# A change to a kernel

A Trainium2 kernel in raw Bass. Each change is traced through the code before it is run; then its result is given, and at the end why.

## The inputs

From the reference program:

~~~python
D_MODEL = 1024
BATCH = 1
SEQ = 512
DEPTH = 1
CTX_LEN = 256
GRID_W = 64
HEAD_DIM = 128
N_Q_HEADS = D_MODEL // HEAD_DIM
N_KV_HEADS = N_Q_HEADS // 4
GQA_GROUP = N_Q_HEADS // N_KV_HEADS
ROPE_AXIS_DIM = HEAD_DIM // 2
ROPE_THETA = 10000.0
Q_BLOCK = 128
CONV_DIM = D_MODEL
CONV_WIDTH = 31
PEER_HEADS = 8
PEER_N_KEYS = 128
PEER_EXPERTS = PEER_N_KEYS * PEER_N_KEYS
PEER_TOPK = 16
PEER_KEY_DIM = 256
PEER_HALF = PEER_KEY_DIM // 2
PEER_CHUNK = 128
N_MOD = 6
EPS = 1e-6
Q_W = N_Q_HEADS * HEAD_DIM
KV_W = N_KV_HEADS * HEAD_DIM
IN_SPLITS = (Q_W, Q_W + KV_W, Q_W + 2 * KV_W, Q_W + 2 * KV_W + 2 * CONV_DIM, Q_W + 2 * KV_W + 2 * CONV_DIM + D_MODEL)
IN_W = IN_SPLITS[-1] + D_MODEL
N_MIXERS = 4
HEAD_DIM_2 = 64
N_Q_HEADS_2 = D_MODEL // HEAD_DIM_2
N_KV_HEADS_2 = 4
GQA_GROUP_2 = N_Q_HEADS_2 // N_KV_HEADS_2
ATTN_Q_DIM = N_Q_HEADS_2 * HEAD_DIM_2
ATTN_KV_DIM = N_KV_HEADS_2 * HEAD_DIM_2
ATTN_IN_DIM = ATTN_Q_DIM + 2 * ATTN_KV_DIM
SWA_WINDOW = 128
def setup_inputs(seed=0):
    out = dict(first_inputs(seed))
    for name, value in second_inputs(seed + 1).items():
        if name != "x":
            out[name + "_2"] = value
    return out
def setup_inputs(seed=0):
    import zlib
    import numpy as np
    out = dict(_drawn_inputs(seed))
    spreads = {}
    factors = {'ctx': 4.949,
     'b_mod': 3.969,
     'norm1_g': 2.966,
     'q_norm_g': 8.0,
     'k_norm_g': 8.0,
     'conv_b': 8.0,
     'conv_ln_g': 3.062,
     'conv_ln_b': 8.0,
     'norm_mix_2': 5.83,
     'norm_ffn_2': 4.054,
     'swa_sinks_2': 30.808}
    for name, (base, spread) in spreads.items():
        noise = np.random.default_rng([zlib.crc32(name.encode()), seed]).standard_normal(out[name].shape)
        drawn = base * np.exp(spread * noise) if base else spread * noise
        out[name] = __import__('jax').numpy.asarray(drawn.astype(out[name].dtype))
    for name, factor in factors.items():
        out[name] = (out[name] * factor).astype(out[name].dtype)
    return out
~~~

## The kernel

This version passes the check below. Parts that the changes do not touch are left out, as marked.

~~~python
from contextlib import ExitStack
import concourse.bass as bass
from concourse import mybir
F32 = mybir.dt.float32
F32R = mybir.dt.float32r
BF16 = mybir.dt.bfloat16
U32 = mybir.dt.uint32
ACT = mybir.ActivationFunctionType
ALU = mybir.AluOpType
AX = mybir.AxisListType
P = 128
D = 1024
KT = D // P
T = 512
TT = T // P
CTX = 256
# ... lines 17 to 19 left out
TAPS = 31
PAD = TAPS // 2
GW = T + 2 * PAD
HP = 16
PH = HP // 2
TOPK = 16
NK = 128
# ... lines 27 to 30 left out
MOD_N = 6 * KT
RAW_SLOTS = 4
MOD1 = 2 * KT
MOD2A = 3 * KT
MOD_RING = RAW_SLOTS
U = MOD1
# ... lines 37 to 51 left out
RAW = RAW_SLOTS
SPLIT = 2
BANKS = 4
SWB = (0, 2, 3, 1)
ZEROS = 32
ATT = NH * TT
DT = TT - 1
# ... lines 59 to 64 left out
SMALL = {}
_at = 0
for _name, _n in (("b_mod", MOD_N), ("norm1", KT), ("norm2", KT), ("final1", KT), ("conv_w", KT * TAPS),
                  ("conv_b", KT), ("ln_g", KT), ("ln_b", KT), ("q_g", 1), ("k_g", 1), ("mix", KT), ("ffn", KT),
                  ("final2", KT), ("c", 2 * KT), ("sinks", NH2), ("slopes", NH2), ("ident", P), ("ones", P),
                  ("perm", P), ("iota", P), ("zero", 1)):
    SMALL[_name] = (_at, _n)
    _at += _n
SMALL_N = _at
ARENA = 20736
A_G = 0
A_CONV = A_G + KT * GW
A_K = A_CONV + KT * T
A_V = A_K + NKV * S1
A_Q = A_V + ST * 2 * P
A_TMP = A_Q + NH * T
A_X = A_TMP + T
# ... lines 82 to 88 stand in the diff
A_ROT = A_QN + 2 * T
A_VF = A_ROT + 2 * T
A_P = A_X
A_PT = A_P + TT * S1
A_M = A_X
A_MOD2 = A_K
A_FOLD = A_MOD2 + RAW_SLOTS * D
A_GATE = A_G
A_XEND = A_X + 4608
assert A_XEND <= ARENA
A_S = 0
A_V1 = 8192
# ... lines 101 to 109 left out
assert A_FOLD + 8 * P <= A_KEYS and A_KEYS + HP * P <= 16384 and A_GE + 4 * T <= ARENA
# ... lines 111 to 113 left out
assert A_VROW + VS * D <= A_QK and A_CW + 2 * PICKS <= ARENA
# ... lines 115 to 122 left out
assert A_R1 >= A_PT2 + 2 * 512
def build(nc, panels, mod2_d, small, xT_d, ctxT_d, rope_d, keys_d, dist_d, w_d, ge_d, out):
    with ExitStack() as ctx:
# ... lines 126 to 130 left out
        raw = sb("raw", [P, RAW, D])
# ... lines 132 to 138 left out
        mod = sb("mod", [P, MOD_N, 2])
# ... lines 140 to 142 left out
        c_act = sb("c_act", [P, KT, 2])
# ... lines 144 to 148 left out
        ar = sb("ar", [P, ARENA])
        ps = ctx.enter_context(nc.psum_tensor("ps", [P, 8, T], F32))
        def area(at, *dims):
            n = 1
            for d in dims:
                n *= d
            v = ar[:, at:at + n]
            if len(dims) == 2:
                v = v.rearrange("p (a b) -> p a b", a=dims[0])
            elif len(dims) == 3:
                v = v.rearrange("p (a b c) -> p a b c", a=dims[0], b=dims[1])
            return v
        def col(name, i=0, n=1):
            at = SMALL[name][0] + i
            return sm[:, at:at + n]
        ident, ones, perm = col("ident", 0, P), col("ones", 0, P), col("perm", 0, P)
        f32 = lambda ap: ap.bitcast(F32)
        def sems(names):
            return [sem(n) for n in names.split()]
        landed = [sem(f"landed{i}") for i in range(RAW)]
        hi_ready = sem("hi_ready")
        lo_ready = sem("lo_ready")
        used = sem("used")
        bank_done = sem("bank_done")
        bank_free = sem("bank_free")
        small_in, x_in, ctx_in, rope_in, keys_in, dist_in, out_written = sems(
# ... lines 175 to 181 stand in the diff
        gate_ready, pair_done, co_mul = sems("gate_ready pair_done co_mul")
        pad_ready = sem("pad_ready")
        tap_done = [sem(f"tap{t}_done") for t in range(KT)]
        ksq, kstat, krt, krstd, kn, krot, kcos, ksin, k_done = sems("ksq kstat krt krstd kn krot kcos ksin k_done")
        qn_ready, qsq, qstat, qrt, qrec, qscale = sems("qn_ready qsq qstat qrt qrec qscale")
        v_feat_ready, v_turned, v_done = sems("v_feat_ready v_turned v_done")
        sc_ready, top_ready, mx_ready, p_ready, rs_ready, pn_ready, pt_ready, pt_done, pv_ready, ohi_ready, o_ready = sems(
            "sc_ready top_ready mx_ready p_ready rs_ready pn_ready pt_ready pt_done pv_ready ohi_ready o_ready")
        cv_sum, cv_mu, cv_xc, cv_sq, cv_used, cv_rt, cv_rstd, cv_t, cv_act, cv_hi, cv_ready = sems(
            "cv_sum cv_mu cv_xc cv_sq cv_used cv_rt cv_rstd cv_t cv_act cv_hi cv_ready")
        mhi_ready, m_ready = sems("mhi_ready m_ready")
        qk_ready, s_ready, s_done, soft_d, soft_e, picks, pick_ready = sems(
            "qk_ready s_ready s_done soft_d soft_e picks pick_ready")
        zeros_ready, zero_out = sems("zeros_ready zero_out")
# ... lines 196 to 198 left out
        cw_ready, v_added = sems("cw_ready v_added")
        ge_out = [sem(f"ge_out{i}") for i in range(4)]
        wg_in = [sem(f"wg_in{i}") for i in range(4)]
        z_ready, zhi_ready, zlo_ready, y_done, y1_ready, fold_g, fold_s = sems("z_ready zhi_ready zlo_ready y_done y1_ready fold_g fold_s")
        v2_feat, v2_turned, v2_done = sems("v2_feat v2_turned v2_done")
        sc2, bias2, mx2, nmx2, e2, snk2, den2, rec2, pn2, pt2, ptc2, pv2, ohi2, o2 = sems(
            "sc2 bias2 mx2 nmx2 e2 snk2 den2 rec2 pn2 pt2 ptc2 pv2 ohi2 o2")
        gs_ready, up_ready, act_done, dhi_ready, dlo_ready, y2_done, out_done = sems("gs_ready up_ready act_done dhi_ready dlo_ready y2_done out_done")
        g_pad = area(A_G, KT, GW)
        conv = area(A_CONV, KT, T)
        kT = area(A_K, NKV, S1)
        v_tok = area(A_V, ST, 2 * P)
        qT = area(A_Q, NH, T)
        v_feat = area(A_VF, NKV, S1)
# ... lines 213 to 225 stand in the diff
        cos, sin = area(A_COS, T), area(A_SIN, T)
        q_n = area(A_QN, 2, T)
        q_rot = area(A_ROT, 2, T)
        prob = area(A_P, TT, S1)
        probT = area(A_PT, 2, ST, P)
        merged = area(A_M, KT, T)
        scores = area(A_S, 64, NK)
        v1, i1 = area(A_V1, 64, TOPK), area(A_I1, 64, TOPK)
        best = area(A_BS, 32, TOPK)
        ij = area(A_IJ, 2, 32 * TOPK)
        keys = area(A_KEYS, HP, P)
        q_key = area(A_QK, 2, T)
# ... lines 238 to 260 left out
        ROUNDS = 1 + (MOD_RING - MOD1) // RAW
        block = ctx.enter_context(nc.Block())
        @block.sync
        def _(sp):
            sp.dma_start(sm[:, :], small).then_inc(small_in, 16)
            def load(g, u):
                sp.dma_start(raw[:, u, :], panels[g]).then_inc(landed[u], 16)
            def load_dyn(i, g0, u):
                sp.wait_ge(lo_ready, i * 4 + (g0 + u - RAW + 1 - U))
                send(i, g0, u)
            def send(i, g0, u):
                sp.dma_start(raw[:, (g0 + u) % RAW, :],
                             panels[bass.ds(i * 4 + (g0 + u), 1)].rearrange("a p n -> (a p) n")).then_inc(landed[(g0 + u) % RAW], 16)
            for u in range(RAW):
                load(u, u)
            def load_mod(h):
                at = slice(MOD_RING + h * RAW, MOD_RING + (h + 1) * RAW)
                sp.dma_start(mod_panels[:, h * RAW:(h + 1) * RAW, :], panels[at].rearrange("a p n -> p a n")).then_inc(mod_in[h], 16)
# ... lines 279 to 283 left out
            for u in range(RAW):
                sp.wait_ge(used, u + 1)
                load(U + u, u)
            with sp.Fori(0, (KV - U - RAW) // 4) as i:
                for u in range(4):
                    load_dyn(i, U + RAW, u)
            for u in range(RAW):
# ... lines 291 to 293 left out
            with sp.Fori(1, (AO + RAW - KV) // 4) as i:
# ... lines 295 to 297 left out
            for n in range(ZEROS):
                rows_ = slice(n * NK // ZEROS, (n + 1) * NK // ZEROS)
                sp.dma_start(w_d[rows_, :, 0:ND].rearrange("i j t -> j i t"),
                             rstd[:, 0:ND].unsqueeze(1).to_broadcast([P, NK // ZEROS, ND])).then_inc(zero_out, 16)
            with sp.Fori((AO + RAW - KV) // 4, (GC + RAW - KV) // 4) as i:
# ... lines 303 to 307 left out
            for n in range(RAW):
                load_mod2(n, n)
            def next_mod2(pair):
                sp.wait_ge(folds2, (pair - 1) * KT)
                for n in range(2 * pair, 2 * pair + 2):
                    load_mod2(n, n % RAW)
            pair_at = {3: 2, 4: 3, 8: 4, 9: 5, 11: 6, 12: 7, 13: 8, 14: 9, 19: 10, 20: 11, 21: 12, 22: 13, 23: 14, 24: 15}
            for n in range(2 * KT + 4):
                load_dyn(0, GC + RAW + n, 0)
# ... lines 317 to 357 left out
        def _(pe):
            def panel(g, u, bank, hi, lo, free, ready=None, each=None):
                pe.wait_ge(lo_ready, g + (1 - U))
                pe.wait_ge(bank_free, free)
                for k in range(KT):
# ... lines 363 to 366 left out
                    pe.matmul(bank, w_h, hi[:, k, :], start=(k == 0), stop=False)
                    pe.matmul(bank, w_h, lo[:, k, :], start=False, stop=False)
                    last = pe.matmul(bank, w_l, hi[:, k, :], start=False, stop=(k == KT - 1))
                    if k == KT - 1:
                        last.then_inc(used, 1)
                    if each:
                        each(k)
            def two_panels(g, hi, lo, free, ready):
                def tile(u, k):
                    if k == 0:
                        pe.wait_ge(lo_ready, g + u + (1 - U))
                        pe.wait_ge(bank_free, free + u)
# ... lines 379 to 384 left out
                    last = pe.matmul(ps[:, u, :], w_l, hi[:, k, :], start=False, stop=(k == KT - 1))
                    if k == KT - 1:
                        last.then_inc(used, 1)
# ... lines 388 to 392 left out
            def strips(first, count, hi, lo, after=None, ready=None, banks=(0, 1, 2, 3), two=False):
# ... lines 394 to 404 left out
                if count > 4:
                    with pe.Fori(1, count // 4) as i:
                        four(i)
            def norm_stat(n, k, src_width=T, bank=4):
                pe.wait_ge(sq_ready, n * KT + k + 1)
                pe.matmul(ps[:, bank, 0:src_width], ones, sq[:, k % 2, 0:src_width], start=(k == 0),
                          stop=(k == KT - 1)).then_inc(sq_used, 1)
            def norm_stats(n, src_width=T, bank=4):
                for k in range(KT):
                    norm_stat(n, k, src_width, bank)
            def norm_total(n, acc, bank=4):
                pe.wait_ge(sq_used, n * KT + KT - 1)
                pe.matmul(ps[:, bank, :], ones, acc, start=True, stop=False)
# ... lines 418 to 435 stand in the diff
                pe.wait_ge(landed[n], 16)
# ... lines 437 to 456 stand in the diff
                    pe.wait_ge(rt_ready, 1)
                pe.matmul(ps[:, 4, 0:CTX], ones, sq_ctx[:, k, :], start=(k == 0), stop=(k == KT - 1)).then_inc(sq_used, 1)
            for n in range(2 * KT):
                if n == 0:
                    two_panels(U, a_hi, a_lo, r_of(U) + 1, (h_ready, 0))
                elif n > 1:
                    panel(U + n, n, ps[:, n % 4, :], a_hi, a_lo, r_of(U) + n + 1)
                if n == 1:
                    for k in range(KT):
                        ctx_stats(k)
            def split3(bank, wu, k, hi, lo, first, last):
                w_h = whi[:, wu % SPLIT, k * P:(k + 1) * P]
                w_l = wlo[:, wu % SPLIT, k * P:(k + 1) * P]
                pe.matmul(bank, w_h, hi, start=first, stop=False)
                pe.matmul(bank, w_h, lo, start=False, stop=False)
                return pe.matmul(bank, w_l, hi, start=False, stop=last)
            def head_stats(n, slot, width=T):
# ... lines 474 to 476 left out
                pe.matmul(ps[:, 4, 0:width], ones, sq[:, slot, 0:width], start=True, stop=True).then_inc(kstat, 1)
# ... lines 478 to 482 left out
            def kv_panel(u):
                g = KV + u
                pe.wait_ge(lo_ready, g + (1 - U))
                pe.wait_ge(bank_free, r_of(g) + 1)
                for k in range(KT):
                    split3(ps[:, u, :], u, k, a_hi[:, k, :], a_lo[:, k, :], k == 0, k == KT - 1)
                for k in range(KT):
                    if u == 0:
                        pe.wait_ge(h_ready, KT + k + 1)
                    last = split3(ps[:, 6 + u // 2, u % 2 * CTX:(u % 2 + 1) * CTX], u, k, b_hi[:, k, 0:CTX], b_lo[:, k, 0:CTX], k == 0, k == KT - 1)
                last.then_inc(used, 1)
# ... lines 494 to 497 left out
            def q_stats(h):
# ... lines 499 to 501 left out
                for t in range(TT):
                    last = pe.matmul(ps[:, 4, h * TT + t:h * TT + t + 1], sq[:, h % 2, t * P:(t + 1) * P], ones[:, 0:1], start=True, stop=True)
                last.then_inc(qstat, 1)
            def turn_values(u):
# ... lines 506 to 510 left out
                for s in range(ST):
                    last = pe.transpose(ps[:, 6 + s // 3, (s % 3) * P:(s % 3 + 1) * P],
                                        v_feat[:, u, s * P:(s + 1) * P], ident)
                last.then_inc(v_turned, 1)
# ... lines 515 to 539 left out
            def att_scores(n):
# ... lines 541 to 546 left out
                else:
                    pe.wait_ge(bank_free, r_of(AO) + 2 * n + 2)
# ... lines 549 to 551 left out
            def att_step(n):
                i, hu, t = n // (2 * TT), n // TT % 2, n % TT
                pe.wait_ge(pn_ready, n + 1)
                for j in range(ST):
                    last = pe.transpose(ps[:, 4 + j // 3, (j % 3) * P:(j % 3 + 1) * P], prob[:, t, j * P:(j + 1) * P], ident)
                last.then_inc(pt_ready, 1)
# ... lines 558 to 562 left out
                for j in range(ST):
                    last = pe.matmul(ps[:, 6 + hu, t * P:(t + 1) * P], v_tok[:, j, hu * P:(hu + 1) * P], probT[:, t % 2, j, :],
                                     start=(j == 0), stop=(j == ST - 1))
                last.then_inc(pv_ready, 1)
# ... lines 567 to 583 left out
            for k in range(KT):
                last = pe.matmul(ps[:, 4, :], ones, conv[:, k, :], start=(k == 0), stop=(k == KT - 1))
            last.then_inc(cv_sum, 1)
            gate_panel(1)
            gate_panel(2)
            for k in range(KT):
                pe.wait_ge(cv_sq, k + 1)
                pe.matmul(ps[:, 5, :], ones, sq[:, k % 2, :], start=(k == 0), stop=(k == KT - 1)).then_inc(cv_used, 1)
            for k in range(3, KT):
                gate_panel(k)
            def mod2_sums(q):
                pe.wait_ge(folds2, (q + 1) * 2 * KT)
                for n in range(4 * q, 4 * q + 4):
                    pe.matmul(ps[:, mod2_bank(n), n:n + 1], fold2[:, n % 8, :], ones[:, 0:1], start=True, stop=True).then_inc(summed2, 1)
# ... lines 598 to 607 left out
            pe.wait_ge(mod_done, 4)
            mod2_sums(6)
            def key_scores(i, u):
                if isinstance(i, int) and u == 3:
                    mod2_sums(7)
                for v in ((u - 1,) if 0 < u < 4 else (3,) if u == 4 else ()):
# ... lines 614 to 618 left out
                    elif v == 3:
                        pe.wait_ge(mod_done, 7)
                    for t in range(TT):
                        last = pe.matmul(ps[:, 4 + v, t * P:(t + 1) * P], q_key[:, v % 2, t * P:(t + 1) * P],
                                         keys[:, bass.ds(i * 4 + v, 1), :], start=True, stop=True)
                    last.then_inc(s_ready, 1)
            strips(WQ, HP, b_hi, b_lo, key_scores, (h_ready, 2 * KT), two=True)
            strips(EU, NK, b_hi, b_lo)
            pe.wait_ge(bank_free, r_of(EU) + NK + 4)
            def rows(g, u, n, split, hi, lo, first=False, last=False, cols=T, rest=None, slot=None):
                pe.wait_ge(lo_ready, g + (1 - U))
                pe.wait_ge(split, n + 1)
                at = u if slot is None else slot
                for d in range(KT):
                    w_h = whi[:, u % SPLIT, d * P:(d + 1) * P]
                    w_l = wlo[:, u % SPLIT, d * P:(d + 1) * P]
                    pe.matmul(ps[:, d, 0:cols], w_h, hi[:, at, 0:cols], start=first, stop=False)
                    pe.matmul(ps[:, d, 0:cols], w_h, lo[:, at, 0:cols], start=False, stop=False)
                    end = pe.matmul(ps[:, d, 0:cols], w_l, hi[:, at, 0:cols], start=False, stop=last)
                    if rest:
                        end = rest(d)
                    if d == KT - 1:
                        end.then_inc(used, 1)
                    elif last:
                        end.then_inc(bank_done, 1)
            def sparse_rows(d):
                if d == 0:
                    pe.wait_ge(v_added, PICKS)
                return pe.transpose(ps[:, d, ND:T], y_rows[:, d * P:(d + 1) * P], ident)
# ... lines 648 to 652 left out
            for u in range(4):
                n = NK - 4 + u
                last = n == NK - 1
                rows(EV + n, u, n, zlo_ready, a_hi, a_lo, last=last, cols=ND, rest=sparse_rows if last else None, slot=z_slot(n))
            pe.wait_ge(y_done, 2)
            for u in range(4):
                first = u == 0
                panel(SW + u, u, ps[:, SWB[u], :], a_hi, a_lo, r_of(SW) + u + 1, (h_ready, 3 * KT) if first else None,
                      (lambda k: norm_stat(3, k, bank=1)) if first else None)
                if u == 2:
                    pe.wait_ge(rt_ready, 4)
            for u in range(2):
                pe.wait_ge(v2_feat, u + 1)
                for s in range(TT):
                    last = pe.transpose(ps[:, 4 + u, s * P:(s + 1) * P], v2_feat_sb[:, u, s * P:(s + 1) * P], ident)
                last.then_inc(v2_turned, 1)
            def total_of_4(i, u):
                if isinstance(i, int) and i == u == 0:
                    norm_total(4, rstd1, bank=6)
            strips(SW + 4, 8, a_hi, a_lo, total_of_4, banks=SWB)
            pe.wait_ge(bank_free, r_of(SO) + 4)
            pe.wait_ge(v2_done, 2)
            groups = [(b, kt, half) for b in range(TT) for kt in range(2) for half in range(2)]
            def swa_scores(n):
                b, kt, half = groups[n]
                rows_ = slice(half * HD2, (half + 1) * HD2)
                if n >= 2:
                    pe.wait_ge(bias2, 4 * (n - 1))
                for r in range(4):
                    dst = ps[:, 2 * (n % 2) + r // 2, (r % 2) * 256 + (P if b == 0 else 0):(r % 2) * 256 + 256]
                    last = pe.matmul(dst, q2[rows_, kt * 4 + r, b * P:(b + 1) * P],
                                     k2[rows_, kt, max(b - 1, 0) * P:(b + 1) * P], start=True, stop=True)
                last.then_inc(sc2, 1)
            def swa_turn(n):
                b, kt, half = groups[n]
# ... lines 688 to 691 left out
                for s in tiles:
                    for r in range(4):
                        last = pe.transpose(ps[:, 4 + s, r * P:(r + 1) * P], s2[:, n % 3, r * 256 + s * P:r * 256 + (s + 1) * P], ident)
                last.then_inc(pt2, 1)
            def swa_values(n):
                b, kt, half = groups[n]
# ... lines 698 to 701 left out
                else:
                    pe.wait_ge(rt_ready, 5)
                rows_ = slice(half * HD2, (half + 1) * HD2)
                kv = 2 * kt + half
                for s in tiles:
                    last = pe.matmul(ps[rows_, 6 + n % 2, :], v2[:, b - 1 + s, kv * HD2:(kv + 1) * HD2], p2T[:, s, :],
                                     start=(s == tiles[0]), stop=(s == 1))
                last.then_inc(pv2, 1)
# ... lines 710 to 722 left out
            pe.wait_ge(bank_free, r_of(DN) + 4)
# ... lines 724 to 728 left out
            for u in range(FT % 4):
                n = FT - FT % 4 + u
                rows(DN + n, u, n, dlo_ready, b_hi, b_lo, last=n == FT - 1)
# ... lines 732 to 734 left out
        def _(act):
            def hi(g, u, i=None):
                act.wait_ge(landed[u % RAW], (g // 4 + ROUNDS) * 16 if i is None else i)
                act.wait_ge(used, g - SPLIT + 1)
                act.activation(whi[:, u % SPLIT, :], raw[:, u % RAW, :], ACT.Copy).then_inc(hi_ready, 1)
            def hi_next(i, first, u):
                hi(i * 4 + (first + u + 1), first + u + 1, (i + ((first + u + 1) // 4 + ROUNDS)) * 16)
            def step(i, first, u):
                hi_next(i, first, u)
                act.wait_ge(used, i * 4 + (first + u + 1))
            def norm_sq_tile(n, k, src, width=T):
                if n or k >= 2:
                    act.wait_ge(sq_used, n * KT + k - 1)
                act.activation(sq[:, k % 2, 0:width], src[:, k, 0:width], ACT.Square).then_inc(sq_ready, 1)
# ... lines 749 to 752 left out
            def norm_root(n, rt, bank=4):
                act.wait_ge(sq_used, (n + 1) * KT)
                act.activation(rt, ps[:, bank, :], ACT.Sqrt, bias=EPS, scale=1.0 / D).then_inc(rt_ready, 1)
            def norm_sq(n, src, width=T, rt=rstd[:, :], tiles=range(KT), made=None):
                for k in tiles:
                    if made:
                        act.wait_ge(made, k + 1)
                    norm_sq_tile(n, k, src, width)
                act.wait_ge(sq_used, (n + 1) * KT)
                act.activation(rt, ps[:, 4, 0:width], ACT.Sqrt, bias=EPS, scale=1.0 / D).then_inc(rt_ready, 1)
            def norm_hi_tile(n, k, dst, shift):
                act.wait_ge(nt_ready, n * KT + k + 1)
                act.activation(dst[:, k, :], nt[:, k % 2, :], ACT.Identity, bias=shift(k)).then_inc(nhi_ready, 1)
            def norm_hi(n, dst, shift):
                for k in range(KT):
                    norm_hi_tile(n, k, dst, shift)
            act.wait_ge(small_in, 16)
# ... lines 770 to 784 stand in the diff
                act.wait_ge(landed[u], (U // 4 + ROUNDS) * 16)
                act.activation(whi[:, u, :], raw[:, u, :], ACT.Copy).then_inc(hi_ready, 1)
            for k in range(KT):
                norm_hi_tile(0, k, a_hi, lambda k: mod[:, k, 0:1])
                if k == 1:
                    row_copy(3)
            act.wait_ge(ctx_in, 16)
            for k in range(KT):
                act.activation(sq_ctx[:, k, :], x_ctx[:, k, :], ACT.Square).then_inc(sq_ready, 1)
            act.wait_ge(used, U + 1)
            hi_next(0, U, 1)
            act.wait_ge(used, U + 2)
            act.activation(sq[:, 0, :], ps[:, 1, :], ACT.Sigmoid).then_inc(gate_ready, 1)
            act.wait_ge(sq_used, 2 * KT)
            act.activation(rstd_c, ps[:, 4, 0:CTX], ACT.Sqrt, bias=EPS, scale=1.0 / D).then_inc(rt_ready, 1)
            def gates(first, count, bank_of):
                with act.Fori(0, count // 4) as i:
# ... lines 802 to 805 left out
            for n in range(2, 2 * KT):
# ... lines 807 to 809 left out
                if n >= KT:
                    k = n - KT
                    act.wait_ge(nt_ready, KT + k + 1)
                    act.activation(b_hi[:, k, 0:CTX], nt[:, k % 2, 0:CTX], ACT.Identity, bias=mod[:, k, 1:2]).then_inc(nhi_ready, 1)
            def head_sq(n, slot, src, width=T):
                act.activation(sq[:, slot, 0:width], src, ACT.Square).then_inc(ksq, 1)
# ... lines 816 to 823 left out
            act.wait_ge(used, KV + 1)
            head_sq(0, 0, ps[:, 0, :])
            hi_next(0, KV, 2)
            act.wait_ge(used, KV + 2)
# ... lines 828 to 835 left out
            for h in range(NH):
# ... lines 837 to 839 left out
                act.activation(q_n[:, h % 2, :], ps[:, h % 4, :], ACT.Copy, scale=col("q_g")).then_inc(qn_ready, 1)
# ... lines 841 to 847 left out
                act.wait_ge(bank_free, BANKS + r_of(Q) + h)
                act.sem_inc(bank_free, 1)
# ... lines 850 to 864 left out
            def att_norm(n):
                t = n % TT
                act.wait_ge(rs_ready, n + 1)
                act.activation(prob[:, t, :], prob[:, t, :], ACT.Copy, scale=tiny[:, 12 + t:13 + t]).then_inc(pn_ready, 1)
            def att_out(m, h, hu):
                act.wait_ge(pv_ready, (m + 1) * TT)
                act.activation(b_hi[:, h, :], ps[:, 6 + hu, :], ACT.Copy).then_inc(ohi_ready, 1)
            def att_step(n):
# ... lines 873 to 878 left out
                act.activation(probT[:, t % 2, :, :].rearrange("p (a s) n -> p a s n", a=2),
                               ps[:, 4:6, 0:3 * P].rearrange("p a (s n) -> p a s n", n=P), ACT.Copy).then_inc(pt_done, 1)
# ... lines 881 to 893 left out
            def gate_step(k, panel_=True, gate=True):
                if panel_:
                    hi_next(k // 4, GC, k % 4)
                if gate:
                    act.wait_ge(used, GC + k + 1)
                    act.wait_ge(cv_sum, 1)
                    act.activation(gate_c[:, k, :], ps[:, k % 4, :], ACT.Sigmoid).then_inc(bank_free, 1)
            def conv_act(k):
# ... lines 902 to 906 left out
                act.activation(b_hi[:, k, :], sq[:, k % 2, :], ACT.Copy).then_inc(cv_hi, 1)
# ... lines 908 to 935 left out
            def merged_hi(k):
                act.wait_ge(pair_done, KT + k + 1)
                act.activation(a_hi[:, k, :], merged[:, k, :], ACT.Copy).then_inc(mhi_ready, 1)
# ... lines 939 to 943 left out
            def only_panels(first, count):
                with act.Fori(0, count // 4) as i:
# ... lines 946 to 958 left out
            norm_hi(2, b_hi, lambda k: mod[:, 3 * KT + k, 0:1])
            def key_queries(n):
# ... lines 961 to 963 left out
                act.wait_ge(used, WQ + n + 1)
                act.activation(q_key[:, u % 2, :], ps[:, u, :], ACT.Copy).then_inc(bank_free, 1)
                act.wait_ge(bank_free, 4 + r_of(WQ) + n + 1)
                act.sem_inc(qk_ready, 1)
            def gelu(i, u):
                hi_next(i, EU, u)
                act.wait_ge(used, i * 4 + (EU + u + 1))
                if not isinstance(i, int) or i:
                    act.wait_ge(ge_out[u], i * 16)
                act.activation(ge_slot[:, u, :], ps[:, u, :], ACT.Gelu).then_inc(bank_free, 1)
                act.wait_ge(bank_free, i * 4 + (4 + r_of(EU) + u + 1))
                act.dma_start(ge_d[bass.ds(i * 4 + u, 1)].rearrange("a p n -> (a p) n"), ge_slot[:, u, :]).then_inc(ge_out[u], 16)
            def soft_exp(h):
                act.wait_ge(soft_d, h + 1)
                rows_ = best[:, h * TT:(h + 1) * TT, :]
                act.activation(rows_, rows_, ACT.Exp).then_inc(soft_e, 1)
            exp_after = [at - 2 for at in TOPS_AT]
# ... lines 981 to 993 left out
            def z_hi(i, u):
                n = i * 4 + u
                act.wait_ge(z_ready, n + 1)
                if not isinstance(n, int) or n >= 4:
                    act.wait_ge(used, n + (EV - 4 + 1))
                act.activation(a_hi[:, z_slot(n) if isinstance(n, int) else u % 4, 0:ND], z[:, u % 2, 0:ND], ACT.Copy).then_inc(zhi_ready, 1)
# ... lines 1000 to 1014 left out
            for k in range(KT):
                act.wait_ge(y_done, k + 1)
                act.wait_ge(used, SW if k == KT - 1 else SW - 1)
                act.activation(a_hi[:, k, :], x[:, k, :], ACT.Copy, scale=gain3[:, k:k + 1]).then_inc(nhi_ready, 1)
# ... lines 1019 to 1023 left out
            act.activation(rstd[:, :], ps[:, 1, :], ACT.Sqrt, bias=EPS * EPS, scale=1.0 / D).then_inc(rt_ready, 1)
# ... lines 1025 to 1034 left out
            groups = [(b, kt, half) for b in range(TT) for kt in range(2) for half in range(2)]
# ... lines 1036 to 1042 left out
            def swa_out(n):
                b, kt, half = groups[n]
                act.wait_ge(pt2, n + 1)
                if b == 0:
                    act.activation(p2T[:, 1, :], ps[:, 5, :], ACT.Copy).then_inc(ptc2, 1)
                else:
                    act.activation(p2T[:, :, :], ps[:, 4:6, :], ACT.Copy).then_inc(ptc2, 1)
            def swa_hi(n):
                b, kt, half = groups[n]
                act.wait_ge(pv2, n + 1)
                rows_ = slice(half * HD2, (half + 1) * HD2)
                act.activation(b_hi[rows_, kt * 4:kt * 4 + 4, b * P:(b + 1) * P],
                               ps[rows_, 6 + n % 2, :].rearrange("p (r t) -> p r t", r=4), ACT.Copy).then_inc(ohi2, 1)
# ... lines 1056 to 1063 left out
            def wide_hi(k):
                act.wait_ge(x_ready, KT + k + 1)
                act.activation(a_hi[:, k, :], x[:, k, :], ACT.Copy, scale=col("ffn", k)).then_inc(nhi_ready, 1)
# ... lines 1067 to 1085 left out
            def hid_hi(i, u):
                n = i * 4 + u
                if not isinstance(n, int) or n >= 4:
                    act.wait_ge(used, n + (DN - 4 + 1))
                act.activation(b_hi[:, u % 4, :], hid[:, bass.ds(n, 1), :] if not isinstance(n, int) else hid[:, n, :],
                               ACT.Copy).then_inc(dhi_ready, 1)
# ... lines 1092 to 1104 left out
        def _(dve):
            def lo(g, u):
                dve.wait_ge(hi_ready, g + (1 - U))
                dve.tensor_tensor(wlo[:, u % SPLIT, :], raw[:, u % RAW, :], f32(whi[:, u % SPLIT, :]), ALU.subtract).then_inc(lo_ready, 1)
            def lo_next(i, first, u):
                lo(i * 4 + (first + u + 1), u + 1)
            def done(i, first, u):
                dve.wait_ge(used, i * 4 + (first + u + 1))
            def step(i, first, u):
                lo_next(i, first, u)
                dve.wait_ge(used, i * 4 + (first + u + 1))
            def norm_rstd(n, r=rstd[:, :]):
                dve.wait_ge(rt_ready, n + 1)
                dve.reciprocal(r, r).then_inc(rstd_ready, 1)
                dve.wait_ge(rstd_ready, n + 1)
            def norm_apply(m, src, gain, shift, hi_, lo_, width=T, r=rstd[:, :], middle=None):
# ... lines 1121 to 1124 left out
                for k in range(KT):
# ... lines 1126 to 1132 left out
                    dve.scalar_tensor_tensor(nt[:, k % 2, 0:width], src[:, k, 0:width], gain(k), r,
# ... lines 1134 to 1139 left out
                    dve.wait_ge(sq_used, n * KT + k)
                dve.tensor_tensor(acc, acc, sq[:, k % 2, :], ALU.add).then_inc(sq_used, 2 if k == 1 else 1)
            def fold(chains_, sem_, base, ks=range(KT)):
                count = len(chains_)
                for k in ks:
                    for c, (dst, src, cond) in enumerate(chains_):
                        w, by = src[:, :, k * P:(k + 1) * P], c_act[:, k, cond:cond + 1]
                        if k == 0:
                            dve.tensor_scalar(dst, w, by, None, ALU.mult).then_inc(sem_, 1)
                        else:
                            dve.wait_ge(sem_, base + ((k - 1) * count + c + 1))
                            dve.scalar_tensor_tensor(dst, w, by, dst, ALU.mult, ALU.add).then_inc(sem_, 1)
# ... lines 1152 to 1164 stand in the diff
                    dve.scalar_tensor_tensor(dst[:, at], mod[:, KT + half * KT // 2:KT + (half + 1) * KT // 2, c], 1.0, col("norm1", half * KT // 2, KT // 2),
                                             ALU.add, ALU.mult).then_inc(sem_, 1)
# ... lines 1167 to 1181 stand in the diff
                    return
                src, acc = g_pad[:, tile, j:j + T], conv[:, tile, :]
                w = col("conv_w", tile * TAPS + j)
                if j == 0:
                    dve.tensor_scalar(acc, src, w, col("conv_b", tile), ALU.mult, ALU.add).then_inc(tap_done[tile], 1)
                else:
                    dve.wait_ge(tap_done[tile], j)
                    dve.scalar_tensor_tensor(acc, src, w, acc, ALU.mult, ALU.add).then_inc(tap_done[tile], 1)
            dve.wait_ge(pad_ready, 1)
            def ctx_low(k):
                dve.wait_ge(nhi_ready, KT + k + 1)
                dve.scalar_tensor_tensor(b_lo[:, k, 0:CTX], nt[:, k % 2, 0:CTX], mod[:, k, 1:2], f32(b_hi[:, k, 0:CTX]),
# ... lines 1194 to 1208 left out
            for p in range(KT):
# ... lines 1210 to 1216 left out
                dve.wait_ge(used, U + 2 * p + 2)
                dve.wait_ge(gate_ready, p + 1)
                dve.tensor_tensor(g_pad[:, p, PAD:PAD + T], sq[:, p % 2, :], ps[:, 2 * p % 4, :], ALU.mult).then_inc(pair_done, 1)
                dve.wait_ge(pair_done, p + 1)
                dve.sem_inc(bank_free, 2)
# ... lines 1222 to 1228 left out
            def head_norm(n, src, gain, dst, width=T):
# ... lines 1230 to 1232 left out
                dve.scalar_tensor_tensor(dst, src, gain, rstd[:, 0:width], ALU.mult, ALU.mult).then_inc(kn, 1)
# ... lines 1234 to 1243 left out
            def early_taps(count):
                for n in range(early[0], early[0] + count):
                    tap(7 if n % 2 else 2, n // 2)
                early[0] += count
# ... lines 1248 to 1252 left out
            dve.sem_inc(bank_free, 1)
# ... lines 1254 to 1259 left out
            dve.sem_inc(bank_free, 1)
# ... lines 1261 to 1265 left out
            dve.sem_inc(bank_free, 2)
# ... lines 1267 to 1339 left out
            for p in range(KT):
# ... lines 1341 to 1344 left out
                dve.wait_ge(used, AO + 2 * p + 2)
# ... lines 1346 to 1348 left out
                dve.sem_inc(bank_free, 2)
                last_taps(2 * p)
            last_taps(2 * KT - 1)
            def fold_half(q, half):
                pair = 2 * q + half
                if half == 0 and q >= 2:
                    dve.wait_ge(summed2, 4 * (q - 1))
                for n in range(2 * pair, 2 * pair + 2):
                    dve.wait_ge(mod2_in[n % RAW], (q + 1) * 16)
                at, ring = q % 2 * 4 + 2 * half, 2 * half
                fold([(fold2[:, at:at + 2, :], mod2_ring[:, ring:ring + 2, :], 0)], folds2, pair * KT)
# ... lines 1360 to 1390 left out
            dve.wait_ge(bank_free, r_of(CO) + BANKS)
            for k in range(KT):
                if k < KT - 1:
                    lo(CO + k + 2, k + 2)
                dve.wait_ge(used, CO + k + 1)
                dve.tensor_tensor(nt[:, k % 2, :], gate_c[:, k, :], ps[:, k % 4, :], ALU.mult).then_inc(co_mul, 1)
                dve.wait_ge(co_mul, KT + k + 1)
                dve.sem_inc(bank_free, 1)
# ... lines 1399 to 1405 left out
            def add_mod2(first, count):
                dve.wait_ge(summed2, first + count)
                dve.tensor_tensor(mod[:, MOD1 + first:MOD1 + first + count, 0], ps[:, mod2_bank(first), first:first + count],
                                  col("b_mod", MOD1 + first, count), ALU.add).then_inc(mod_done, 1)
            add_mod2(0, KT)
            dve.wait_ge(mod_done, 4)
            def add_to_x(first, count, gain, ready0, arrived):
                with dve.Fori(0, count // 4) as i:
                    for u in range(4):
# ... lines 1415 to 1419 left out
                        else:
                            dve.scalar_tensor_tensor(xn, ps[:, u, :], mod[:, bass.ds(n + gain, 1), 0], xn, ALU.mult, ALU.add).then_inc(x_ready, 1)
                        dve.wait_ge(x_ready, n + (ready0 + 1))
                        dve.sem_inc(bank_free, 1)
            for k in range(KT):
# ... lines 1425 to 1429 left out
                dve.scalar_tensor_tensor(x[:, k, :], ps[:, k % 4, :], mod[:, 2 * KT + k, 0:1], x[:, k, :], ALU.mult, ALU.add).then_inc(x_ready, 1)
                dve.wait_ge(x_ready, k + 1)
                dve.sem_inc(bank_free, 1)
                if k < 6:
                    fold_half(4 + k // 2, k % 2)
                if k == 6:
                    add_mod2(KT, 2 * KT)
                    dve.wait_ge(mod_done, 5)
                    dve.scalar_tensor_tensor(gs2[:, :], mod[:, 4 * KT:5 * KT, 0], 1.0, col("norm2", 0, KT), ALU.add, ALU.mult).then_inc(mod_done, 1)
                    dve.wait_ge(mod_done, 6)
            norm_rstd(2)
            norm_apply(2, x, lambda k: gs2[:, k:k + 1], lambda k: mod[:, 3 * KT + k, 0:1], b_hi, b_lo, middle=lambda: lo(WQ + 1, 1))
# ... lines 1442 to 1461 left out
            def top16(src, rep, vals_, idx, before=None):
                made = [pick(dve.max(v[:, 0:8], s)) for v, s in zip(vals_, src)]
                for c, (m, v, s, r, x) in enumerate(zip(list(made), vals_, src, rep, idx)):
# ... lines 1465 to 1471 left out
                for m, v, r in zip(made[len(src):], vals_, rep):
# ... lines 1473 to 1489 left out
            assert A_TK + 2 * C * 256 + 3 * C * TOPK <= A_KEYS
            def axis_tops(h, c):
                rows_ = range((2 * h + c) * TT, (2 * h + c + 1) * TT)
                dve.wait_ge(s_done, 2 * h + c + 1)
                picked()
                top16([scores[:, n, :] for n in rows_], s_rep, [v1[:, n, :] for n in rows_], [i1u[:, n, :] for n in rows_])
            def pair_tops(h):
                rows_ = range(h * TT, (h + 1) * TT)
# ... lines 1498 to 1504 left out
                top16([flat(v) for v in cand], cand_rep, [best[:, n, :] for n in rows_], [pos[:, t, :] for t in range(TT)])
# ... lines 1506 to 1527 left out
            def token_picks(h):
                at_ = slice(h * HK, (h + 1) * HK)
# ... lines 1530 to 1532 left out
                for t in range(TT):
                    a_ = slice(h * HK + t * TOPK, h * HK + (t + 1) * TOPK)
# ... lines 1535 to 1542 left out
                a_ = slice(h * HK + DT * TOPK, (h + 1) * HK)
# ... lines 1544 to 1577 left out
            dve.wait_ge(mod_done, 7)
# ... lines 1579 to 1637 left out
            def await_bank(k, layer, first_of_next):
                if k < KT - 1:
                    dve.wait_ge(bank_done, layer * (KT - 1) + k + 1)
                else:
                    dve.wait_ge(used, first_of_next)
# ... lines 1643 to 1645 left out
            for k in range(KT):
                await_bank(k, 0, SW)
                dve.scalar_tensor_tensor(x[:, k, :], ps[:, k, :], mod[:, 5 * KT + k, 0:1], x[:, k, :], ALU.mult, ALU.add).then_inc(y_done, 1)
# ... lines 1649 to 1653 left out
            for u in range(1, 4):
                lo_next(0, SW, u)
                if u == 1:
                    dve.wait_ge(used, SW + 1)
                    dve.tensor_tensor(k2[:, 0, :], ps[:, SWB[0], :], rstd[:, :], ALU.mult).then_inc(bank_free, 1)
                if u == 2:
                    dve.wait_ge(used, SW + 2)
                    dve.tensor_tensor(k2[:, 1, :], ps[:, SWB[1], :], rstd[:, :], ALU.mult).then_inc(bank_free, 1)
            for u in range(2):
                dve.wait_ge(used, SW + u + 3)
                dve.tensor_tensor(v2_feat_sb[:, u, :], ps[:, SWB[2 + u], :], rstd[:, :], ALU.mult).then_inc(v2_feat, 1)
            dve.wait_ge(v2_feat, 2)
            dve.sem_inc(bank_free, 2)
# ... lines 1667 to 1672 left out
            for n in range(8):
                if n:
                    lo_next(0, SW + 4, n)
                dve.wait_ge(used, SW + 4 + n + 1)
                dve.scalar_tensor_tensor(q2[:, n, :], ps[:, SWB[n % 4], :], HD2 ** -0.5, rstd[:, :], ALU.mult, ALU.mult).then_inc(bank_free, 1)
# ... lines 1678 to 1681 left out
            def swa_bias(n):
                b, kt, half = groups[n]
# ... lines 1684 to 1691 left out
                for r in range(4):
                    h = 8 * kt + 4 * half + r
                    at = P if b == 0 else 0
# ... lines 1695 to 1715 left out
            def swa_lo(n):
                b, kt, half = groups[n]
                rows_ = slice(half * HD2, (half + 1) * HD2)
                dve.wait_ge(ohi2, n + 1)
                at = slice(b * P, (b + 1) * P)
                dve.tensor_tensor(b_lo[rows_, kt * 4:kt * 4 + 4, at], ps[rows_, 6 + n % 2, :].rearrange("p (r t) -> p r t", r=4),
                                  f32(b_hi[rows_, kt * 4:kt * 4 + 4, at]), ALU.subtract).then_inc(o2, 1)
            dve.wait_ge(dist_in, 16)
            dve.wait_ge(bank_free, r_of(SO) + 4)
# ... lines 1725 to 1735 left out
            for k in range(KT):
# ... lines 1737 to 1739 left out
                dve.sem_inc(bank_free, 1)
# ... lines 1741 to 1745 left out
            def gate_up(i, first=False):
                for u in range(4):
# ... lines 1748 to 1751 left out
                    dve.wait_ge(used, i * 4 + (GU + u + 1))
                    if u % 2 == 0:
# ... lines 1754 to 1757 left out
                        dve.sem_inc(bank_free, 1)
                    else:
                        at = slice(p, p + 1) if isinstance(p, int) else bass.ds(p, 1)
                        dve.tensor_tensor(hid[:, at, :], ps[:, u, :], rstd[:, :], ALU.mult).then_inc(up_ready, 1)
                        dve.wait_ge(up_ready, p + 1)
                        dve.sem_inc(bank_free, 1)
                        dve.wait_ge(gate_ready, p + (2 * KT + 1))
                        dve.tensor_tensor(hid[:, at, :], hid[:, at, :], sq[:, u // 2, :], ALU.mult).then_inc(act_done, 1)
# ... lines 1766 to 1788 left out
        def _(pool):
            nc.gpsimd.memset(g_pad[:, :, 0:PAD], 0.0)
            nc.gpsimd.memset(g_pad[:, :, PAD + T:GW], 0.0).then_inc(pad_ready, 1)
            pool.wait_ge(small_in, 16)
            experts = w_d.rearrange("i j (t o) -> (i j t) o", o=1)
            def column(s):
                h, k = s // TOPK, s % TOPK
                at = (h * TT + DT) * TOPK + k
# ... lines 1797 to 1837 left out
def kernel(**inputs):
# ... lines 1839 to 1869 left out
    half, quarter = P // 2, P // 4
# ... lines 1871 to 1876 left out
        first = d % half < quarter
# ... lines 1878 to 1907 left out
~~~

## The check

Each version is built for the chip and then run in the instruction-level simulator with its race detector on. The run must end, and the outputs must be finite and agree with the reference within bounds. A version can fail by a data race, a semaphore race, a deadlock, NaN or inf, wrong values, a read of memory that it has not written, or a refusal by the build. The simulator fills memory that was never written with NaN and refuses most reads of bytes that still belong to an earlier tile.

## Change 1, to the kernel above

~~~diff
--- before.py
+++ after.py
@@ -82,7 +82,7 @@
 A_MOD = A_CONV
 A_XCTX = A_MOD + (MOD1 - MOD_RING) * D
 A_ROWS = A_XCTX + KT * CTX + CTX
-assert A_ROWS + 4 * RAW_SLOTS * P - 2 * P <= ARENA
+assert A_ROWS + 4 * P <= ARENA
 A_COS = A_X
 A_SIN = A_COS + T
 A_QN = A_SIN + T
@@ -175,7 +175,7 @@
             "small_in x_in ctx_in rope_in keys_in dist_in out_written")
         mod_in = [sem(f"mod_in{i}") for i in range(3)]
         mod2_in = [sem(f"mod2_in{i}") for i in range(4)]
-        c_ready, folds, folds2, summed2, mod_done, half_done, row_ready, cols_done = sems("c_ready folds folds2 summed2 mod_done half_done row_ready cols_done")
+        c_ready, folds2, summed2, mod_done, half_done, row_ready, cols_done = sems("c_ready folds2 summed2 mod_done half_done row_ready cols_done")
         sq_ready, sq_used, rt_ready, rstd_ready, nt_ready, nhi_ready, h_ready = sems(
             "sq_ready sq_used rt_ready rstd_ready nt_ready nhi_ready h_ready")
         x_ready = sem("x_ready")
@@ -213,13 +213,10 @@
         q_scale = tiny[:, 16:16 + NH * TT]
         x_ctx = area(A_XCTX, KT, CTX)
         rstd_c = area(A_XCTX + KT * CTX, CTX)
-        mod_rows = area(A_ROWS, (4 * RAW - 2) * P)
+        mod_rows = area(A_ROWS, 4, P)
         sq_ctx = area(A_MOD + RAW * D, KT, CTX)
         mod_panels = area(A_MOD, MOD1 - MOD_RING, D)
-        fold1 = g_pad[:, 3, PAD:PAD + T].rearrange("p (s c n) -> p s c n", s=2, c=2)
-        mod_groups = ((0, raw[:, :, :], 4), (KT, mod_panels[:, 4:8, :], 4), (6, mod_panels[:, 2:4, :], 2),
-                      (KT + 4, mod_panels[:, 8:12, :], 4))
-        row_used = (4, 8, 10, 14)
+        mod_groups = ((0, raw[:, :, :]), (KT, mod_panels[:, 4:8, :]), (4, mod_panels[:, 0:4, :]), (KT + 4, mod_panels[:, 8:12, :]))
         mod2_ring = area(A_MOD2, RAW, D)
         fold2 = area(A_FOLD, 8, P)
         gate_c = area(A_GATE, KT, T)
@@ -418,18 +415,17 @@
                 pe.wait_ge(sq_ready, n * KT + KT)
                 pe.matmul(ps[:, bank, :], ones, sq[:, (KT - 1) % 2, :], start=False, stop=True).then_inc(sq_used, 1)
             def rows_of(g):
-                first, src, count = mod_groups[g]
+                first, src = mod_groups[g]
                 for k in range(KT):
-                    last = pe.matmul(ps[0:2, 5 + g % 2, 0:count * P].rearrange("p (a b) -> p a b", a=count), c_act[:, k, :],
-                                     src[:, :, k * P:(k + 1) * P], start=(k == 0), stop=(k == KT - 1))
-                last.then_inc(used, count)
-            def turn_rows(g, bank):
-                first, src, count = mod_groups[g]
-                pe.wait_ge(row_ready, g + 1)
-                for j in range(count):
-                    at = 2 * (first + j)
-                    last = pe.matmul(ps[:, bank, at:at + 2], mod_rows[0:2, g * RAW * P - (g == 3) * 2 * P + j * P:][:, 0:P], ident[0:2, 0:2],
-                                     start=True, stop=True)
+                    for j in range(RAW):
+                        last = pe.matmul(ps[32 * j:32 * j + 2, 5 + g % 2, 0:P], c_act[:, k, :], src[:, j, k * P:(k + 1) * P],
+                                         start=(k == 0), stop=(k == KT - 1))
+                last.then_inc(used, RAW)
+            def turn_rows(g):
+                at, bank = 2 * (g % 2), g // 2 * RAW
+                for j in range(RAW):
+                    rows_ = slice(32 * j, 32 * j + 2)
+                    last = pe.matmul(ps[:, bank + j, at:at + 2], mod_rows[rows_, g, :], ident[rows_, rows_], start=True, stop=True)
                 last.then_inc(cols_done, 1)
             pe.wait_ge(c_ready, 1)
             for n in range(RAW):
@@ -437,20 +433,18 @@
             rows_of(0)
             pe.wait_ge(mod_in[1], 16)
             rows_of(1)
+            pe.wait_ge(row_ready, RAW * 2)
+            turn_rows(0)
+            turn_rows(1)
             norm_total(0, rstd[:, :])
             pe.wait_ge(mod_in[0], 16)
-            turn_rows(0, 7)
-            turn_rows(1, 7)
             rows_of(2)
             pe.wait_ge(mod_in[2], 16)
             rows_of(3)
-            turn_rows(2, 3)
-            pe.wait_ge(folds, 2 * KT)
-            for n in (4, 5):
-                for c in range(2):
-                    last = pe.matmul(ps[:, 3, 2 * n + c:2 * n + c + 1], fold1[:, n - 4, c, :], ones[:, 0:1], start=True, stop=True)
-                last.then_inc(used, 1)
-            turn_rows(3, 3)
+            pe.wait_ge(row_ready, RAW * 4)
+            pe.wait_ge(rt_ready, 1)
+            turn_rows(2)
+            turn_rows(3)
             def ctx_stats(k):
                 pe.wait_ge(sq_ready, KT + k + 1)
                 if k == 0:
@@ -770,15 +764,15 @@
             c_in = col("c", 0, 2 * KT).rearrange("p (a b) -> p a b", b=2)
             act.activation(c_act[:, :, :], c_in, ACT.Silu).then_inc(c_ready, 1)
             def row_copy(g):
-                count = mod_groups[g][2]
-                at = g * RAW * P - (g == 3) * 2 * P
-                act.wait_ge(used, row_used[g])
-                act.activation(mod_rows[0:2, at:at + count * P], ps[0:2, 5 + g % 2, 0:count * P], ACT.Copy).then_inc(row_ready, 1)
+                act.wait_ge(used, RAW * (g + 1))
+                for j in range(RAW):
+                    rows_ = slice(32 * j, 32 * j + 2)
+                    act.activation(mod_rows[rows_, g, :], ps[rows_, 5 + g % 2, 0:P], ACT.Copy).then_inc(row_ready, 1)
             row_copy(0)
+            row_copy(1)
             act.wait_ge(x_in, 16)
             for k in range(KT):
                 sum_sq_tile(0, k, rstd[:, :])
-            row_copy(1)
             norm_root(0, rstd[:, :])
             row_copy(2)
             for u in range(2):
@@ -1152,13 +1146,11 @@
             for k in range(1, KT - 1):
                 add_sq(0, k, rstd[:, :])
             dve.wait_ge(c_ready, 1)
-            dve.wait_ge(mod_in[0], 16)
-            fold([(fold1[:, 0:2, c, :], mod_panels[:, 0:2, :], c) for c in range(2)], folds, 0)
             norm_rstd(0)
-            def add_bias(half, bank, sem_):
+            def add_bias(half, sem_):
                 at = slice(half * KT // 2, (half + 1) * KT // 2)
                 halves = lambda ap: ap.rearrange("p (a n) c -> p a n c", a=2)[:, :, at, :]
-                dve.tensor_tensor(halves(mod[:, 0:MOD1, :]), halves(ps[:, bank, 0:2 * MOD1].rearrange("p (n c) -> p n c", c=2)),
+                dve.tensor_tensor(halves(mod[:, 0:MOD1, :]), ps[:, half * RAW:(half + 1) * RAW, 0:4].rearrange("p j (a c) -> p a j c", a=2),
                                   halves(col("b_mod", 0, MOD1).unsqueeze(2).to_broadcast([P, MOD1, 2])), ALU.add).then_inc(sem_, 1)
                 dve.wait_ge(sem_, 1)
                 for c, dst in enumerate((gs1, gs1c)):
@@ -1167,15 +1159,14 @@
                 dve.wait_ge(sem_, 3)
             lo(U, 0)
             dve.wait_ge(cols_done, 2)
-            add_bias(0, 7, half_done)
-            dve.sem_inc(bank_free, BANKS - 1)
+            add_bias(0, half_done)
+            dve.sem_inc(bank_free, BANKS)
             dve.sem_inc(o_ready, 2)
             def other_half():
                 lo(U + 1, 1)
                 dve.wait_ge(used, U)
                 dve.wait_ge(cols_done, 4)
-                add_bias(1, 3, mod_done)
-                dve.sem_inc(bank_free, 1)
+                add_bias(1, mod_done)
             norm_apply(0, x, lambda k: gs1[:, k:k + 1], lambda k: mod[:, k, 0:1], a_hi, a_lo, middle=other_half)
             def tap(tile, j):
                 if j >= TAPS:
~~~

### Trace

1. Hunks in order.
 - The arena assert becomes `A_ROWS + 4 * P`.
 - Semaphore `folds` goes.
 - `mod_rows` becomes [P, 4, P]. `fold1` and `row_used` go. `mod_groups` has four groups of four panels.
 - `rows_of` writes partitions 32j:32j+2 of bank 5+g%2. `turn_rows` writes banks g//2*4+j, columns 2*(g%2).
 - The PE sequence moves turns 0 and 1 before `norm_total`, and waits `row_ready` 16 and `rt_ready` 1 before turns 2 and 3.
 - `row_copy` makes four copies, and `row_copy(1)` moves up.
 - DVE drops the fold, and `add_bias` reads four banks. `bank_free` gets 4 at once.

2. Space. A_CONV = 8*542 = 4336. A_XCTX = 4336+12*1024 = 16624. A_ROWS = 16624+2048+256 = 18928. The end is now 19440 against 20736 (formerly 20720). The new range lies inside the old one, but partitions 32, 64 and 96 are new. The later owners there are `q_rot` and `v_feat`, from the K/V and Q stages. Those stages come behind PE work queued after `turn_rows(3)`, since their inputs need panels at KV and beyond. The x_ctx and rstd_c areas end at 18928. No overlap.

3. Panel mapping. `mod_panels` holds panels 4..15. Group 1 takes indices 4:8, panels 8..11 (first = 8). Group 2 takes 0:4, panels 4..7 (first = 4). Group 3 takes 8:12, panels 12..15. `load_mod(h)` fills h*4:(h+1)*4, so group 1 needs `mod_in[1]`, group 2 `mod_in[0]`, group 3 `mod_in[2]`. PE waits for exactly those. The dropped DVE wait on `mod_in[0]` guarded only the removed fold.

4. `rows_of` legality. The output starts at partitions 0, 32, 64, 96 with M=2 and K=128: column tiles (0, 32j). The Trainium skill's TensorE page gives those four starts as the permitted ones. Could float32r forcing all column groups matter? `lo` subtracts `f32(whi)` from an uncast `raw`, which points to fp32 `raw`; the allocator's default type is in left-out lines. The output is 128 fp32, inside a bank.

5. Accumulation. At k=0, four `start=True` matmuls hit one bank in four quadrants, then k=1 accumulates. Does the start of j=1 erase j=0's bits? The skill's PSUM page makes the clear per bank and written 32-partition quadrant, so the four groups are independent. k=7 stops each. `last` is j=3 of k=7, and matmuls complete in program order, so `used` += 4 covers all of them. Totals are 4, 8, 12, 16; `row_copy(g)` waits 4(g+1), and DVE's `used, U` is 16. SP's reload of `raw` waits for `used` 1..4, reached only when group 0 has finished.

6. `turn_rows`. K=2 at row tile 32j, M=128, the moving operand is ident[32j:32j+2, 32j:32j+2], a 2x2 identity. The output column c is row c of the copy: correct. Different row tiles of one tiling mode may not write one bank and quadrant together. Tile j writes bank j for g=0 and g=1, bank 4+j for g=2 and g=3: one row tile per bank. `turn_rows(1)` has `start=True` in the same banks at columns 2:4; it clears bits, not the data in 0:2, and nothing accumulates there.

7. Banks 5 and 6. `rows_of(2)` rewrites bank 5 after `row_ready` >= 8, which means copies 0 and 1 (four increments each) finished. `rows_of(3)` rewrites 6, covered too. `turn_rows(2)` writes 4..7 after `row_ready` 16, so copies 2 and 3 have left 5 and 6. Bank 4 holds the norm total; ACT's `norm_root` reads it and raises `rt_ready`, and PE waits for 1. Bank 7 has no earlier reader.

8. Copy/matmul overlap: ACT copies bank 5 while PE fills bank 6; distinct banks. DVE's first `add_bias` reads 0..3 after `cols_done` 2, while PE writes 4, 5, 6. Distinct.

9. `add_bias` shapes. `ps[:, half*4:half*4+4, 0:4]` viewed as p a j c is [P, 2, 4, 2]. The destination halves are [P, 2, 4, 2], at a*8+half*4+j. For half 0, a=0 is group 0 and a=1 group 1, at columns 2a: matches. For half 1, groups 2 and 3 give 4..7 and 12..15. One tensor input is in PSUM, the bias in SBUF.

10. Release of banks 0..3. `bank_free` += 4 follows `wait_ge(sem_, 3)`, past the read of all four banks. The old 3+1 reached the same total, so later thresholds keep their meaning; `other_half` no longer touches bank 3.

11. Banks 4..7 have no `bank_free` guard: could `ctx_stats(0)` overwrite bank 4 while DVE still reads it in `add_bias(1)`? It waits `sq_ready` 9, the first `sq_ctx` square. ACT issues that after `norm_hi_tile(0, 7)`, which waits `nt_ready` 8. Tile 4 and later scale by `gs1[:, 4]` onward, which `add_bias(1)` produces, and that function waits for its own reads. The place where `middle` runs is left out, but correct gains require it before tile 4. Closed by `act.wait_ge(nt_ready, n * KT + k + 1)`. Banks 5..7 are next written later still.

12. Deadlock. PE needs `row_ready` 8; ACT does copies 0 and 1 needing only `used` 8, already issued. ACT then squares, DVE adds, PE totals, ACT roots, and copy 2 waits `used` 12 from `rows_of(2)`. Copy 3 sits after `norm_hi_tile` 1, needing `nt_ready` 2. DVE reaches that after `cols_done` 2, now available earlier. `other_half` needs `cols_done` 4, hence copy 3, as before; turn 2 now also waits for copy 3, but nobody waits for `cols_done` 3. `rt_ready` 1 depends on none of these. No cycle, provided `middle` is called after tile 1, a requirement the old `turn_rows(3)` also had.

13. Overwritten sources. `sq_ctx` covers `mod_panels` 4 and 5, read by `rows_of(1)`, finished at `used` 8. Convolution taps overwrite `mod_panels` 0..3 after DVE has waited `used` 16. Removing `fold1` frees `g_pad[:, 3]` early; its later writer is the gate product. No printed line still names `folds`.

14. Weighing. No certain fault was found. The riskiest new access is `add_bias(1)` reading banks 4..7 against `ctx_stats`, closed by the `nt_ready` then `sq_ready` chain. Remaining doubt lies in unseen types and the hidden body of `norm_apply`. The forecast is a pass.

Verdict before the run: it passes the check (chance of passing: 83 in 100).

### Result

The version passed the check. It also gave the right result on a Trainium2 chip.

## Why change 1 passed

A near version failed with a data race:

~~~text
PsumBankConflict: PSUM bank conflict (core 0): PE WRITE(ps) and the earlier PE WRITE(ps) both use PSUM bank 7, partitions 0-31, and nothing orders them: the earlier instruction is PE instruction #65 and engine PE is only synchronized with PE instructions through #32. PSUM collision: two Tensor Engine matmuls from different row tiles (stationary operands at SBUF partitions 0 and 32, tiling mode 32x128) write the same PSUM bank quadrant (partitions 0-127 and 0-127) without ordering. The PE array runs different row tiles of one tiling mode concurrently; on trn2 this is NRT error 1004 (PSUM_COLLISION) at 4 or more fp32 columns per matmul and silently wrong sums at 1-2 columns.
[cut]
~~~

From that version to this one (the hunks that bear on the fault; 2 others are left out):

~~~diff
--- before.py
+++ after.py
@@ -422,10 +422,9 @@
                                          start=(k == 0), stop=(k == KT - 1))
                 last.then_inc(used, RAW)
-            def turn_rows(g, bank):
-                first, src = mod_groups[g]
-                pe.wait_ge(row_ready, RAW * (g + 1))
+            def turn_rows(g):
+                at, bank = 2 * (g % 2), g // 2 * RAW
                 for j in range(RAW):
-                    at, rows_ = 2 * (first + j), slice(32 * j, 32 * j + 2)
-                    last = pe.matmul(ps[:, bank, at:at + 2], mod_rows[rows_, g, :], ident[rows_, rows_], start=True, stop=True)
+                    rows_ = slice(32 * j, 32 * j + 2)
+                    last = pe.matmul(ps[:, bank + j, at:at + 2], mod_rows[rows_, g, :], ident[rows_, rows_], start=True, stop=True)
                 last.then_inc(cols_done, 1)
             pe.wait_ge(c_ready, 1)
@@ -435,13 +434,16 @@
             pe.wait_ge(mod_in[1], 16)
             rows_of(1)
-            turn_rows(0, 7)
+            pe.wait_ge(row_ready, RAW * 2)
+            turn_rows(0)
+            turn_rows(1)
             norm_total(0, rstd[:, :])
-            turn_rows(1, 7)
             pe.wait_ge(mod_in[0], 16)
             rows_of(2)
             pe.wait_ge(mod_in[2], 16)
             rows_of(3)
-            turn_rows(2, 3)
-            turn_rows(3, 3)
+            pe.wait_ge(row_ready, RAW * 4)
+            pe.wait_ge(rt_ready, 1)
+            turn_rows(2)
+            turn_rows(3)
             def ctx_stats(k):
                 pe.wait_ge(sq_ready, KT + k + 1)
@@ -1146,8 +1148,8 @@
             dve.wait_ge(c_ready, 1)
             norm_rstd(0)
-            def add_bias(half, bank, sem_):
+            def add_bias(half, sem_):
                 at = slice(half * KT // 2, (half + 1) * KT // 2)
                 halves = lambda ap: ap.rearrange("p (a n) c -> p a n c", a=2)[:, :, at, :]
-                dve.tensor_tensor(halves(mod[:, 0:MOD1, :]), halves(ps[:, bank, 0:2 * MOD1].rearrange("p (n c) -> p n c", c=2)),
+                dve.tensor_tensor(halves(mod[:, 0:MOD1, :]), ps[:, half * RAW:(half + 1) * RAW, 0:4].rearrange("p j (a c) -> p a j c", a=2),
                                   halves(col("b_mod", 0, MOD1).unsqueeze(2).to_broadcast([P, MOD1, 2])), ALU.add).then_inc(sem_, 1)
                 dve.wait_ge(sem_, 1)
~~~

The easiest place to break was the output bank of `turn_rows`. Its stationary operand is `mod_rows[rows_, g, :]` with `rows_ = slice(32 * j, 32 * j + 2)`, so the four matmuls of one call sit in four row tiles, which may run at the same time. Both the message and the skill's PSUM page state the deciding rule: two matmuls from different row tiles of one tiling mode may not write one bank and quadrant unordered. Program order on PE does not count as that order.

The near version wrote `ps[:, bank, at:at + 2]` with bank 7 for every j. The message names bank 7 and stationary partitions 0 and 32. The pair is likely j = 0 and j = 1 of `turn_rows(0, 7)`: two `rows_of` calls make 64 matmuls, and #65 fits the first turn. PE was synchronized only through #32, which fits the wait on the first row copies.

Here `ps[:, bank + j, at:at + 2]` gives each row tile its own bank: 0 to 3 for groups 0 and 1, 4 to 7 for groups 2 and 3. Earlier users of banks 4 to 7 are ordered by `pe.wait_ge(rt_ready, 1)` (norm total, bank 4) and `pe.wait_ge(row_ready, RAW * 4)` (banks 5 and 6). `add_bias` reads the new layout as `ps[:, half * RAW:(half + 1) * RAW, 0:4]`.

The trace in hindsight. The forecast was right. Step 6 decided it: one row tile per bank; step 7 closed the earlier users of banks 4 to 7.

Step 2 is false where it says "The later owners there are `q_rot` and `v_feat`": `prob`, `probT` and `merged`, all based on A_X, also cover parts of 18928 to 19440. They come later still, so no fault follows.

The other recounted numbers hold: `used` 4, 8, 12, 16; `row_ready` 8 and 16; `bank_free` 4.

Step 4's fp32 type and steps 11 and 12's placing of `middle` rested on left-out lines. The pass supports the shapes, the operand legality and the absence of deadlock, without showing those lines.

To carry over. When matmuls are moved to stationary operands at different 32-partition starts, check that no two row tiles of one tiling mode write the same PSUM bank and quadrant without a wait or an explicit drain between them, and that whatever used the newly chosen banks before is waited for.
